# A change to a kernel

A Trainium2 kernel in raw Bass. Each change is traced through the code before it is run; then its result is given, and at the end why.

## The inputs

From the reference program:

~~~python
D_MODEL = 1024
BATCH = 1
SEQ = 256
DEPTH = 2
N_A = DEPTH // 2
N_B = DEPTH - N_A
LRU_WIDTH = D_MODEL
LRU_HEADS = 8
LRU_BLOCK = LRU_WIDTH // LRU_HEADS
LRU_CONV = 4
LRU_C = 8.0
N_HEADS = 8
HEAD_DIM = D_MODEL // N_HEADS
Q_BLOCK = 128
D_FF = 3 * D_MODEL
FFN_CONV = 3
DN_ALPHA = (2 * DEPTH) ** 0.25
DN_BETA = (8 * DEPTH) ** -0.25
LN_EPS = 1e-5
GRID_W = 64
CTX_LEN = 256
A_GROUPS = 4
A_GROUP_DIM = 128
A_WIDTH = A_GROUPS * A_GROUP_DIM
B_WIDTH = 512
CONV_WIDTH = 31
CONV_PAD = (CONV_WIDTH - 1) // 2
AB_IN = A_WIDTH + 2 * B_WIDTH
AB_MIX = A_WIDTH + B_WIDTH
C_HEADS = 4
C_KV_HEADS = 2
C_GROUP = C_HEADS // C_KV_HEADS
C_HEAD_DIM = 128
C_WIDTH = C_HEADS * C_HEAD_DIM
C_KV_WIDTH = C_KV_HEADS * C_HEAD_DIM
D_HEADS = 4
D_NOPE = 128
D_ROPE = 64
D_V = 128
Q_LORA = 384
KV_LORA = 256
D_WIDTH = D_HEADS * D_V
CD_IN = C_WIDTH + 2 * C_KV_WIDTH + Q_LORA + KV_LORA + D_ROPE
CD_MIX = C_WIDTH + D_WIDTH
ROPE_THETA = 10000.0
N_GROUPS = 4
EXPERTS_PER_GROUP = 8
TOP_K = 2
def setup_inputs(seed=0):
    out = dict(first_inputs(seed))
    for name, value in second_inputs(seed + 1).items():
        if name != "x":
            out[name + "_2"] = value
    return out
def setup_inputs(seed=0):
    import zlib
    import numpy as np
    out = dict(_drawn_inputs(seed))
    spreads = {}
    factors = {'lru_b_in': 3.617,
     'lru_conv_b': 4.266,
     'lru_b_gates': 8.0,
     'lru_b_out': 6.014,
     'ffn_conv_b': 6.565,
     'ctx_2': 3.014,
     'norm_mix_g_2': 3.889,
     'conv_b_2': 7.22,
     'conv_norm_g_2': 5.1,
     'q_norm_g_2': 8.0,
     'k_norm_g_2': 8.0,
     'cq_norm_g_2': 8.0,
     'ckv_norm_g_2': 8.0,
     'router_grp_b_2': 8.0,
     'router_exp_b_2': 5.64}
    for name, (base, spread) in spreads.items():
        noise = np.random.default_rng([zlib.crc32(name.encode()), seed]).standard_normal(out[name].shape)
        drawn = base * np.exp(spread * noise) if base else spread * noise
        out[name] = __import__('jax').numpy.asarray(drawn.astype(out[name].dtype))
    for name, factor in factors.items():
        out[name] = (out[name] * factor).astype(out[name].dtype)
    return out
~~~

## The kernel

This version passes the check below. Parts that the changes do not touch are left out, as marked.

~~~python
from contextlib import ExitStack
import numpy as np
import concourse.bass as bass
from concourse import mybir
ALU = mybir.AluOpType
ACT = mybir.ActivationFunctionType
AX = mybir.AxisListType
F32 = mybir.dt.float32
BF16 = mybir.dt.bfloat16
I32 = mybir.dt.int32
ds = bass.ds
P = 128
D = 1024
KT = D // P
S = 256
N2 = 2 * S
NH = 8
FF = 3 * D
CH = 512
# ... lines 20 to 22 left out
MSLOTS = 6
MOD_SLOT = 7
PAIRS = 7
# ... lines 26 to 29 left out
B = 64
NTOK = [2 * S, S]
NBLK = [2 * (((2 * n + NE * B) // B + 1) // 2) for n in NTOK]
# ... lines 33 to 67 left out
    for turn in range(NE // 2):
# ... lines 69 to 121 left out
class Chain:
    def __init__(self, eng, sem):
        self.eng, self.sem, self.n, self.turn, self.per, self.start = eng, sem, 0, None, 0, 0
# ... lines 125 to 128 left out
    def wait(self, n):
# ... lines 130 to 136 left out
        self.turn, self.per, self.start = turn, per, self.n
    def end_loop(self, turns=None):
        assert self.n - self.start == self.per, (self.n - self.start, self.per)
        self.turn = None
        if turns is not None:
            self.n = self.start + self.per * turns
def build(nc, a):
    ctx = ExitStack()
    with ctx:
        def sb(name, shape, dt=F32):
            return ctx.enter_context(nc.sbuf_tensor(name, shape, dt))
        def sem(name):
            return ctx.enter_context(nc.semaphore(name))
# ... lines 150 to 152 left out
        X = sb("X", [P, KT, N2])
        H, S3 = (ring[:, MSLOTS + j, :].rearrange("p (k n) -> p k n", k=KT) for j in range(2))
        S1 = sb("S1", [P, KT, N2])
        S2 = sb("S2", [P, KT, N2])
# ... lines 157 to 159 left out
        modv = sb("modv", [P, 2, 48, 2])
        gsv = sb("gsv", [P, 4, KT, 2])
        cs = sb("cs", [P, 16])
        rw = sb("rw", [P, 2, KT, 36])
        rb = sb("rb", [1, 2, 36])
# ... lines 165 to 171 left out
        T = ctx.enter_context(nc.psum_tensor("T", [P, 8, 512], F32))
        def tabv(name, n, off=0, rows=P):
            return tab[0:rows, TAB[name] + off:TAB[name] + off + n]
        def vc(name, i=0, n=1):
            return vec[:, VEC[name] + i:VEC[name] + i + n]
        ident, ones = tabv("ident", P), tabv("ones", P)
        def flat(t):
            return t[:, :, :].rearrange("p a n -> p (a n)")
        def part(t, off, *dims):
            n = int(np.prod(dims))
            v = flat(t)[:, off:off + n]
            if len(dims) == 2:
                return v.rearrange("p (a b) -> p a b", a=dims[0])
            if len(dims) == 3:
                return v.rearrange("p (a b c) -> p a b c", a=dims[0], b=dims[1])
            return v
# ... lines 188 to 192 left out
        chunks, c0 = [], {}
# ... lines 194 to 222 left out
        def slot(c, k=KT, n=CH):
            return ring[:, slot_of[c], 0:k * n].rearrange("p (k n) -> p k n", k=k)
        def mslot(s, k=KT, n=CH):
            return ring[:, s, 0:k * n].rearrange("p (k n) -> p k n", k=k)
        w_landed = sems("w_landed", SLOTS)
        full, free = sems("bank_full", 4), sems("bank_free", 4)
# ... lines 229 to 235 stand in the diff
                        ("lgT1", 1), ("logit1", 1), ("rows1", 4), ("rank1", 2), ("comb1", 4)]:
            u0[name] = n_units
            n_units += n
        def bank(u, n=2 * S):
            return T[:, u % 4, 0:n]
        def pair(u):
            return T[:, u % 4, :].rearrange("p (a n) -> p a n", a=2)
        def take(pe, u):
            if u >= 4:
                pe.wait_ge(free[u % 4], u // 4)
        def got(eng, u):
            eng.wait_ge(full[u % 4], u // 4 + 1)
        def read(eng, u):
            eng.wait_ge(free[u % 4], u // 4 + 1)
# ... lines 250 to 255 left out
        last_unit = {}
        last_unit.update({
            c0["lru_in"] + j: (u0["lru_x"] + 2 * j + 1 if j < 2 else u0["lru_y1"] + 2 * j - 4) for j in range(4)})
        last_unit.update({c0["gates"]: u0["gates"] + 7})
        last_unit.update({c0["lru_out"] + j: u0["lru_out"] + 2 * j + 1 for j in range(2)})
# ... lines 261 to 267 stand in the diff
        last_unit.update({c0["out_cd"] + j: u0["out_cd"] + 2 * j + 1 for j in range(2)})
        s_const, s_tab, s_late, s_zero = sem("s_const"), sem("s_tab"), sem("s_late"), sem("s_zero")
        s_first = sems("s_first", 4)
        s_cs = sem("s_cs")
        s_sp = sem("s_sp")
        xbr_ready, a_ready = sem("xbr_ready"), sem("a_ready")
        m2_ready, mult_ready, hy_ready = sem("m2_ready"), sem("mult_ready"), sem("hy_ready")
        ln_src, ln_mean, ln_xc, ln_sq, ln_var = sem("ln_src"), sem("ln_mean"), sem("ln_xc"), sem("ln_sq"), sem("ln_var")
        ln_std, ln_nrm, x_ready = sem("ln_std"), sem("ln_nrm"), sem("x_ready")
        f_full, f_id, f_conv, f_gelu = sem("f_full"), sem("f_id"), sem("f_conv"), sem("f_gelu")
        g_ready, g_used = sem("g_ready"), sem("g_used")
        mod_acc_ready, mod_sum, mod_out = sem("mod_acc_ready"), sem("mod_sum"), sem("mod_out")
        f_gate, mod_red = sem("f_gate"), sem("mod_red")
# ... lines 281 to 287 stand in the diff
        act_own, dve_own = sem("act_own"), sem("dve_own")
        s_out = sem("s_out")
        r = {k: sem(k) for k in (
# ... lines 291 to 294 left out
        r["landed"] = {m: sem(f"landed{m}") for m in range(2, MSLOTS)}
        cd_sq, cd_qk, cd_n, cd_rot = sem("cd_sq"), sem("cd_qk"), sem("cd_n"), sem("cd_rot")
        so_a, so_m, so_e, so_n = sem("so_a"), sem("so_m"), sem("so_e"), sem("so_n")
        so_b, so_t, so_c, so_o = sem("so_b"), sem("so_t"), sem("so_c"), sem("so_o")
        spare_landed = sem("spare_landed")
        sc_done = (32 * PAIRS, 16 * (N_MIX + 1), 16 * (N_WIDE + 1))
        LATE, LATE_N = max(NBLK) + 2, max(NBLK) // 2 - 2 * PAIRS
        early_read, early_came = sem("early_read"), sems("early_came", 5)
        part_landed = sems("part_landed", 2)
        block = ctx.enter_context(nc.Block())
# ... lines 305 to 310 stand in the diff
            return float(P) ** -0.5 if n < 8 else 192.0 ** -0.5
        def first_turn(eng, l):
            return 1 + eng.value_load(plan[0:1, 0, 0:1], min_val=NE // 2 - 1, max_val=NBLK[0] // 2 - 1) if l else 0
# ... lines 314 to 328 left out
        zw_at = [v[:, h, 0:CAUSAL] for v, n in ((part(H, 0, 4, 512), 4), (part(S3, 3072, 2, 512), 2),
                                                (part(S1, 0, 2, 512), 2)) for h in range(n)]
        Hx, Hc = part(H, 0, 8, S), part(H, 2048, 8, S)
        rs_ctx = std[:, 0, S:N2]
# ... lines 333 to 339 stand in the diff
        gwT, y_last = part(S1, 0, 512), part(S1, 3072, D)
        g0, g1 = part(H, 0, 4, D), part(S3, 0, 4, D)
        qk, vC, cq = part(S1, 0, 4, 512), part(S1, 2048, 4, 256), part(S1, 3072, 3, S)
# ... lines 343 to 350 left out
        def spare(c):
            if c == 0:
                return X[:, :, S:N2]
# ... lines 354 to 360 stand in the diff
            def released(c):
                for l in range(2):
                    t, j = divmod(c - c0[f"ffn{l}"], 5)
# ... lines 364 to 372 left out
                sp_.wait_ge(full[u % 4], u // 4 + 1)
            def static(c):
# ... lines 375 to 378 left out
                sp_.dma_start(slot(c, k, n), src).then_inc(w_landed[slot_of[c]], 16)
            def ffn(l):
# ... lines 381 to 385 left out
                def load(i, p, j):
# ... lines 387 to 390 left out
                    sp_.dma_start(slot(c, src.shape[1], src.shape[2]), src).then_inc(w_landed[slot_of[c]], 16)
# ... lines 392 to 417 left out
            def moe(l):
# ... lines 419 to 423 left out
                def load(m, w, at=None, sem_=None):
# ... lines 425 to 430 left out
                for m in (3, 4, 5, 2, 0, 1):
                    if l == 0 and m == 0:
                        u = u0["dft2"] + 3
                        sp_.wait_ge(full[u % 4], u // 4 + 1)
# ... lines 435 to 442 left out
                    load(m, weights[m % 3][l][m // 3:m // 3 + 1], sem_=even[m] if m < 2 else None)
                t0 = first_turn(sp_, l)
                if l == 1:
                    sp_.wait_ge(so_a, 16)
                    load_parts(0, 2, 3, part_home[1], part_landed[1])
                for j, u in ((1, (u0["out_ab"] + 7, None)[l]), (0, u0[f"rows{l}"] + 2 * TT[l] - 1)):
                    if u is None:
                        sp_.wait_ge(so_c, 16)
                    else:
                        sp_.wait_ge(full[u % 4], u // 4 + 1)
                    load(j, weights[j][l][2:3], MSLOTS + j, odd[j])
                def expert_of(i, s):
                    at = turn_of_layer(i, t0, l)
# ... lines 456 to 460 left out
                def gate_up_at(e, at, sems_):
                    for j in range(2):
                        load(j, weights[j][l][ds(e, 1)], at + j, sems_[j])
# ... lines 464 to 469 left out
                def refill_in_parts(n, e, at, sems_, read_all):
# ... lines 471 to 479 left out
                def turn(i, at, sems_, first_down=0, parts=(False, False), refill=True, ahead=None, nth_part=None):
                    if refill:
                        gate_up_at(expert_of(i + 1, 0), at, sems_)
                    a0, b0 = expert_of(i, 0), expert_of(i, 1)
                    if nth_part is not None:
                        refill_in_parts(nth_part, b0, 3, (r["landed"][3], r["landed"][4]), 2 * i + 2)
                    else:
                        gate_up(i, b0)
                    if parts[0]:
                        down_rest(i, 0, a0)
                    elif first_down is not None:
                        down(i, 0, a0 if first_down == 0 else expert_of(i + 1, 0))
                    if ahead is not None:
                        refill_in_parts(ahead, expert_of(i + 2, 0), *((MSLOTS, odd) if ahead == 2 else (0, even)), 2 * i + 3)
                    if parts[1]:
                        down_rest(i, 1, b0)
                    else:
                        down(i, 1, b0)
# ... lines 498 to 536 left out
            sp_.dma_start(slot(0)[:, :, half:CH], chunks[0][:, :, half:CH]).then_inc(w_landed[0], 16)
# ... lines 538 to 542 left out
            ffn(1)
            for c in range(c0["in_ab"], c0["in_cd"]): static(c)
            moe(0)
            for c in range(c0["in_cd"], len(chunks)): static(c)
            moe(1)
            for j in range(2):
                sp_.wait_ge(n_nrm, 8 * 4 + 4 * j + 4)
                sp_.dma_start(a["out"].rearrange("(k p) n -> p k n", p=P)[:, 4 * j:4 * j + 4, :],
                              H[:, 4 * j:4 * j + 4, 0:S]).then_inc(s_out, 16)
            sp_.wait_ge(s_out, 32)
        @block.tensor
        def _(pe):
            def landed(c):
                pe.wait_ge(w_landed[slot_of[c]], 16 * nth[c])
            def dense(c, n_tiles, rhs, u, width, k_tiles=KT, n=CH, m0=0, ready=None, each=None):
                w = slot(c, k_tiles, n)
                per = 512 // width
                for m in range(n_tiles):
                    if m % per == 0:
                        take(pe, u + m // per)
                    for k in range(k_tiles):
                        if m == 0 and ready is not None:
                            pe.wait_ge(ready[0], ready[1] + k + 1)
                        if m == 0 and each is not None:
                            each(k)
                        ins = pe.matmul(bank(u + m // per)[:, (m % per) * width:(m % per + 1) * width],
                                        w[:, k, (m0 + m) * P:(m0 + m + 1) * P], rhs(k),
                                        start=(k == 0), stop=(k == k_tiles - 1))
                    if m % per == per - 1 or m == n_tiles - 1:
                        ins.then_inc(full[(u + m // per) % 4], 1)
# ... lines 573 to 582 left out
            def keep_busy(n, bank_=5):
                for _ in range(n):
                    pe.matmul(T[:, bank_, :], zb[:, 0:P], zb[:, :], start=True, stop=True)
# ... lines 586 to 606 left out
            def layer_norm(i):
# ... lines 608 to 614 left out
                if i % 2 == 0:
                    for b in range(4):
                        ins = pe.matmul(T[:, 4 + b, :], zb[:, 0:P], zb[:, :], start=True, stop=False,
                                        skip_group_check=True)
# ... lines 619 to 670 left out
            def norm_sums(r, k_tiles=KT, n=N2, sq=S1, off=0):
                for k in range(k_tiles):
                    if k % 2 == 0:
                        pe.wait_ge(n_sq, nsq0[r] + k // 2 + 1)
                    ins = quarter_sums(sq[:, off + k, 0:n], n, k == 0, k == k_tiles - 1)
                ins.then_inc(n_ms, 1)
            def norm_spread(r, n=N2):
                pe.wait_ge(n_rs, r + 1)
                spread(n).then_inc(n_bc, 1)
            def norm(r, k_tiles=KT, n=N2, sq=S1, off=0):
                norm_sums(r, k_tiles, n, sq, off)
# ... lines 682 to 711 stand in the diff
                take(pe, u)
                pe.matmul(bank(u)[:, 0:tt * NE], tabv("before", P), rt[:, 0:tt * NE], start=True, stop=False,
                          skip_group_check=True)
# ... lines 715 to 717 left out
                ins.then_inc(full[u % 4], 1)
# ... lines 719 to 724 left out
                ins.then_inc(full[u % 4], 1)
# ... lines 726 to 738 left out
            def experts(l):
# ... lines 740 to 798 left out
                def down(i, s, elsewhere=False, home=0, last=True):
# ... lines 800 to 809 left out
                    for f in range(MJ):
                        off = (f % 2) * P + (f // 2) * B
                        for n in range(2):
                            out = T[n * B:(n + 1) * B, 4 + s, :]
                            w = (part_home[l] if f < home else wd)[:, f, n * 512:(n + 1) * 512]
                            if elsewhere:
                                at = 4 * (f % 2) + 2 * n
                                out, w = out.rearrange("p (a n) -> p a n", a=2), spare(f // 2)[:, at:at + 2, :]
# ... lines 818 to 826 stand in the diff
                up(t0, 0, 0, even, 1, in_parts=True)
                pe.wait_ge(r["planned"], l + 1)
                ql = final_turn(pe, l, 0)
                tl = t0 + ql
                in_front = (2 * PAIRS + 1) * l
                def turn(i, at, sems_, nth_, at1, sems1, nth1, elsewhere=False, homes=(0, 0), late=False, first=False,
                         down_early=False, came=(None, None), next_in_parts=False):
                    turn_hidden(i, 0)
                    if first:
                        up(i, 1, at1, sems1, nth1, in_parts=True)
                    turn_tokens(i + 1)
                    if not first:
                        up(i, 1, at1, sems1, nth1, in_parts=not late, came=came[0])
                    down(i, 0, elsewhere, homes[0])
                    turn_hidden(i, 1)
                    if down_early:
                        down(i, 1, home=homes[1])
                    if not late:
                        up(i + 1, 0, at, sems_, nth_, in_parts=next_in_parts, came=came[1])
                    if not down_early:
                        down(i, 1, home=homes[1])
                    if late:
                        up(i + 1, 0, at, sems_, nth_)
                def mixed_turn(i, at, sems_, nth_, nth1, wide=True, wide_next=True, came=None):
# ... lines 851 to 955 left out
            for j in range(2):
                landed(5 + j)
                dense(5 + j, 4, lambda k: kt8(hy, k), u0["lru_out"] + 2 * j, S,
                      ready=(hy_ready, 0) if j == 0 else None)
# ... lines 960 to 964 left out
            for what, h in att_order:
                u = att_u[what, h]
                if what in "kq":
                    if h % 2 == 0:
                        landed(c + "kq".index(what) + h)
                    dense(c + "kq".index(what) + h // 2 * 2, 2, lambda k: x1[:, k, :], u, S, m0=h % 2 * 2,
                          ready=(x_ready, 8) if (what, h) == ("k", 0) else None)
# ... lines 972 to 992 left out
                elif what == "b":
# ... lines 994 to 996 left out
                    ins = pe.matmul(bank(u)[:, S:CAUSAL], tabv("suffix", P), ll[:, S:CAUSAL], start=True, stop=True,
                                    skip_group_check=True)
                else:
                    ww = zw_at[h]
                    pe.matmul(bank(u, S), vv[:, 0, h * P:(h + 1) * P], ww[:, 0:S], start=True, stop=False,
                              skip_group_check=True)
# ... lines 1003 to 1049 left out
            for g in range(4):
# ... lines 1051 to 1053 left out
                for st in range(2):
# ... lines 1055 to 1059 left out
                    ins.then_inc(full[u % 4], 1)
            for g in range(4):
# ... lines 1062 to 1069 left out
                                        tabv("sin_l", S, t * S), start=False, stop=(t == 1))
                ins.then_inc(full[u % 4], 1)
            c, u = c0["out_ab"], u0["out_ab"]
# ... lines 1073 to 1106 stand in the diff
                if t % 2 == 0:
                    take(pe, u + 4 + t // 2)
                for k in range(KT):
                    ins = pe.matmul(pair(u + 4 + t // 2)[:, t % 2, :], H[:, k, t * P:(t + 1) * P],
                                    slot(c + 1)[:, k, 256:512], start=(k == 0), stop=(k == KT - 1))
                if t % 2 == 1:
                    ins.then_inc(full[(u + 4 + t // 2) % 4], 1)
            u = u0["ss_qk"]
            pe.wait_ge(cd_sq, 1)
            for j in range(4):
                take(pe, u + j)
                pe.matmul(bank(u + j), ones, cdsq[:, j, :], start=True, stop=True).then_inc(full[(u + j) % 4], 1)
# ... lines 1119 to 1124 left out
            for j in range(3):
# ... lines 1126 to 1128 left out
                pe.matmul(out, tabv("swap", P), rhs, start=True, stop=True).then_inc(full[(u + j) % 4], 1)
# ... lines 1130 to 1137 left out
            ins.then_inc(full[(u + 1) % 4], 1)
# ... lines 1139 to 1143 left out
            ins.then_inc(full[u % 4], 1)
# ... lines 1145 to 1206 left out
            for t in range(4):
# ... lines 1208 to 1213 left out
                ins.then_inc(full[(u + t) % 4], 1)
# ... lines 1215 to 1244 left out
            weighted(15)
            pe.wait_ge(so_o, 16)
            for j in range(2):
# ... lines 1248 to 1258 stand in the diff
            A = nc.scalar.activation
            def ln_squares(i):
                nc.scalar.preload_act_table(ACT.Sqrt)
# ... lines 1262 to 1267 left out
            def ln_bias(i):
                for k in range(KT):
                    act.wait_ge(ln_nrm, 8 * i + k + 1)
                    A(x1[:, k, :], lns[:, k, :], ACT_F, bias=vc("ln_b", 8 * i + k)).then_inc(x_ready, 1)
# ... lines 1272 to 1290 left out
            def norm_squares(r, src, k_tiles=KT, n=N2, sq=S1, off=0, wait=None):
                for j in range(k_tiles // 2):
                    if wait is not None:
                        wait(2 * j + 1)
                    A(sq[:, off + 2 * j:off + 2 * j + 2, 0:n], src[:, 2 * j:2 * j + 2, 0:n],
                      ACT.Square).then_inc(n_sq, 1)
# ... lines 1297 to 1307 stand in the diff
            def norm(r, src, k_tiles=KT, n=N2, sq=S1, off=0, wait=None, shift=None, table=None):
                nc.scalar.preload_act_table(ACT.Sqrt)
                norm_squares(r, src, k_tiles, n, sq, off, wait)
                norm_root(r, k_tiles, n)
                if table is not None:
                    nc.scalar.preload_act_table(table)
                if shift is not None:
                    norm_shift(shift, n)
            def evac(u, out, n=512, rows=P, in_=None, scale=1.0, func=ACT_F, bias=0.0):
                got(act, u)
                A(out, bank(u, n)[0:rows, :] if in_ is None else in_, func, scale=scale, bias=bias)\
                    .then_inc(free[u % 4], 1)
# ... lines 1320 to 1327 stand in the diff
                act.wait_ge(r["ge"], l + 1)
                A(rt[:, 992:992 + 5 * tt], rt[:, 992:992 + 5 * tt], ACT.Exp).then_inc(r["gx"], 1)
            def experts(l):
# ... lines 1331 to 1376 left out
                def store(q, s):
# ... lines 1378 to 1384 left out
                    at = nc.s_assert_within(q, 2 * PAIRS, NBLK[l] // 2 - 1, skip_runtime_bounds_check_because=
# ... lines 1386 to 1395 left out
                def turn(q):
                    gate(t0 + q, 1)
                    hand_over(q, 0)
                    gate_next(q, False)
                    hand_over(q, 1)
# ... lines 1401 to 1519 left out
            act.wait_ge(u_zero, 1)
# ... lines 1521 to 1533 left out
            for m in range(4):
                got(act, ua + 4 + m)
                A(S1[:, 4 + m, 0:S], pair(ua + 4 + m)[:, 0, :], ACT.Sigmoid).then_inc(x_gate, 1)
# ... lines 1537 to 1544 left out
            for g in range(4):
                evac(u0["dft2"] + g, S1[:, g, :])
            norm(1, S3, 4, sq=S1, off=4, wait=lambda k: act.wait_ge(yc_ready, k + 1), table=ACT.Silu)
# ... lines 1548 to 1557 stand in the diff
            for j in range(2):
                evac(u + 2 + j, qk[:, 2 + j, :])
            read(act, u + 3)
            A(flat(S3)[:, 0:2048], flat(S1)[:, 0:2048], ACT.Square).then_inc(cd_sq, 1)
# ... lines 1562 to 1570 left out
            A(part(S3, 2048, 768), part(S1, 3072, 768), ACT.Square).then_inc(cd_sq, 1)
# ... lines 1572 to 1575 left out
            A(part(S3, 3072, 1024), part(S2, 0, 1024), ACT.Square).then_inc(cd_sq, 1)
# ... lines 1577 to 1598 left out
            for n in range(16):
                if n + 2 < 16:
                    powers(n + 2)
# ... lines 1602 to 1611 stand in the diff
            V = nc.vector
            STT = V.scalar_tensor_tensor
            def layer_norm(i):
# ... lines 1615 to 1625 left out
            def residual(units, i):
                for j, u in enumerate(units):
# ... lines 1628 to 1632 left out
                    ins.then_inc(free[u % 4], 1)
            def ffn(l):
# ... lines 1635 to 1641 left out
                def mod_steps(i, p, nv, first, n):
                    for q in range(first, min(first + n, 16 * nv)):
# ... lines 1644 to 1650 left out
                        else:
                            own.wait(last[j, v])
# ... lines 1653 to 1677 left out
                def turn(i, p, nv, following):
# ... lines 1679 to 1760 left out
            def norm_rs(r, n=N2):
                dve.wait_ge(n_std, r + 1)
                V.reciprocal(std[:, 1, 0:n // 4], std[:, 0, 0:n // 4]).then_inc(n_rs, 1)
# ... lines 1764 to 1775 stand in the diff
                    src = bank(u)[:, v * S:(v + 1) * S] if half_ is None else pair(u)[:, half_, :]
                    ins = STT(out=X[:, k, v * S:(v + 1) * S], in0=src, scalar=modv[:, l, which * 8 + k, v:v + 1],
                              in1=X[:, k, v * S:(v + 1) * S], op0=ALU.mult, op1=ALU.add)
                return ins
            rel = rt[:, 720:728]
            def rows(l, turn, n):
                step = 4 // TT[l]
                for t in range(TT[l]):
# ... lines 1784 to 1786 left out
                    dve.wait_ge(r["oh_own"], (0 if turn is None else turn * 5) + (n + step * (t + 1)))
# ... lines 1788 to 1796 left out
            def route(l):
# ... lines 1798 to 1807 left out
                cnt, nb, ends, st = (rt[:, 752 + 32 * j:784 + 32 * j] for j in range(4))
                bc = lambda x, w: x.to_broadcast([P, tt, w])
# ... lines 1810 to 1816 stand in the diff
                own(STT(out=t4, in0=t4, scalar=-100.0, in1=iota(4), op0=ALU.mult, op1=ALU.add))
                own(V.tensor_reduce(gi_, t4, AX.X, ALU.min))
# ... lines 1819 to 1822 left out
                V.tensor_tensor(ge, G, bc(gm, 4), ALU.subtract).then_inc(free[u % 4], 1)
# ... lines 1824 to 1841 left out
                V.tensor_tensor(onehot[:, 0:tt, :].rearrange("p t (e j) -> p t e j", e=2),
                                tab[:, TAB["iota"] + 1:TAB["iota"] + 1 + B].unsqueeze(1).unsqueeze(1)
                                .to_broadcast([P, tt, 2, B]),
                                slot1.unsqueeze(3).to_broadcast([P, tt, 2, B]), ALU.is_equal).then_inc(r["oh"], 1)
# ... lines 1846 to 1851 left out
                V.tensor_copy(cnt, bank(u + 1, NE)).then_inc(free[(u + 1) % 4], 1)
                own.wait(n1)
                own.wait(n2)
                own(V.tensor_scalar(less, krow, kcol, None, ALU.is_lt))
                V.tensor_reduce(rcol, less, AX.X, ALU.add).then_inc(r["ranked"], 1)
                dve.wait_ge(r["ranked"], l + 1)
                V.tensor_scalar(eq, tabv("order", NE, 0, NE), rcol, None, ALU.is_equal)
                V.tensor_copy(rt[:, 544:544 + n], bank(u, n)).then_inc(free[u % 4], 1)
# ... lines 1860 to 1876 left out
                nx = nb_ - NE
                cmp_ = flat(S1)[0:1, 2048:2048 + nx * NE].rearrange("p (b e) -> p b e", b=nx)
                io = tab[0:1, TAB["iota"]:TAB["iota"] + nb_]
                fl = rt[0:1, 880:880 + nb_ + 1]
                for j in range(1, 3):
                    read(dve, u0[f"rows{l}"] + 2 * tt - j)
                n1 = own.mark(V.tensor_tensor(st, ends, nb, ALU.subtract))
                own(V.tensor_tensor(cmp_, ends[0:1, :].unsqueeze(1).to_broadcast([1, nx, NE]),
                                    io[:, 0:nx].unsqueeze(2).to_broadcast([1, nx, NE]), ALU.is_le))
                own(V.tensor_reduce(fl[:, NE + 1:nb_ + 1].unsqueeze(2), cmp_, AX.X, ALU.add))
                own.mark(V.tensor_scalar(fl[:, NE + 1:nb_ + 1], fl[:, NE + 1:nb_ + 1], float(NE - 1), None, ALU.min))
# ... lines 1888 to 1899 left out
                own.wait(n1)
            def places_of_tokens(l):
# ... lines 1902 to 1916 left out
                own.wait(n1)
                own.mark(V.tensor_reduce(gm, oh1, AX.X, ALU.add))
                own.wait(n2)
# ... lines 1920 to 1944 left out
            def experts(l):
# ... lines 1946 to 1957 left out
                def rows_in_y():
# ... lines 1959 to 1963 left out
                    for k in range(2):
                        at, kept, moved = rt[:, 688 + 4 * k:688 + 4 * k + tt], rt[:, 980:980 + tt], rt[:, 984:984 + tt]
# ... lines 1966 to 2114 left out
            def scales(l):
                for q in range(2 * l, 2 * l + 2):
                    w = q % 2
                    gain = vc(("norm_mix_g", "norm_ffn_g")[w], 8 * l, 8).unsqueeze(2).to_broadcast([P, 8, 2])
# ... lines 2119 to 2162 left out
            def gated_x(m):
# ... lines 2164 to 2166 left out
                V.tensor_tensor(U[:, m, 0, PADC:PADC + S], pair(u)[:, 1, :], S1[:, 4 + m, 0:S], ALU.mult)\
                    .then_inc(free[u % 4], 1)
                read(dve, u)
            def taps(m, t, v0, v1):
# ... lines 2171 to 2174 left out
                else:
                    own.wait(last[m, v0])
# ... lines 2177 to 2205 left out
            dve.wait_ge(n_std, 2)
            V.reciprocal(std[:, 1, 0:P], std[:, 0, 0:P]).then_inc(n_rs, 1)
            dve.wait_ge(n_bc, 2)
# ... lines 2209 to 2223 stand in the diff
                    op0=ALU.mult, op1=ALU.mult))
            STT(out=part(S1, 1024, 1024), in0=part(S1, 1024, 1024), scalar=vc("k_g"), in1=part(S3, 1024, 1024),
# ... lines 2226 to 2228 left out
            for j in range(3):
# ... lines 2230 to 2235 left out
                ins.then_inc(free[(u + j) % 4], 1)
# ... lines 2237 to 2249 left out
            def scaled(j, out):
                u = u0["uq"] + j
                got(dve, u)
                V.tensor_tensor(out.rearrange("p (a n) -> p a n", a=2), pair(u),
                                std[:, 0:1, 0:S].to_broadcast([P, 2, S]), ALU.mult).then_inc(free[u % 4], 1)
# ... lines 2255 to 2271 left out
            V.tensor_tensor(t2, bank(u + 2, S), sin, ALU.mult).then_inc(free[(u + 2) % 4], 1)
            own(V.tensor_copy(kr[:, S:N2], bank(u + 1)[:, S:N2]))
            V.tensor_tensor(kr[:, 0:S], bank(u + 1, S), cos, ALU.mult).then_inc(free[(u + 1) % 4], 1)
# ... lines 2275 to 2305 left out
            for j in range(4):
                u = u0["out_cd"] + j
                got(dve, u)
# ... lines 2309 to 2319 stand in the diff
            for dst_, src in (
                (X[:, :, S:N2], a["ctxT"].rearrange("(k p) n -> p k n", p=P)),
                (rw[:, 0], a["router_w"][0].rearrange("(k p) n -> p k n", p=P)),
# ... lines 2323 to 2327 left out
            pool.memset(flat(S2)[:, 0:4 * 2 * (S + 2 * PADC)], 0.0).then_inc(u_zero, 1)
# ... lines 2329 to 2335 left out
            pool.dma_start(y_rows[NO_ROW:NO_ROW + P].rearrange("p (a n) -> p a n", n=CH // 2),
                           zv.unsqueeze(1).to_broadcast([P, 4, CH // 2])).then_inc(r["zeroed"], 16)
# ... lines 2338 to 2373 left out
def kernel(**inputs):
# ... lines 2375 to 2379 left out
    def tiles(v):
# ... lines 2381 to 2406 left out
~~~

## The check

Each version is built for the chip and then run in the instruction-level simulator with its race detector on. The run must end, and the outputs must be finite and agree with the reference within bounds. A version can fail by a data race, a semaphore race, a deadlock, NaN or inf, wrong values, a read of memory that it has not written, or a refusal by the build. The simulator fills memory that was never written with NaN and refuses most reads of bytes that still belong to an earlier tile.

## Change 1, to the kernel above

~~~diff
--- before.py
+++ after.py
@@ -229,7 +229,7 @@
         u0, n_units = {}, 0
         for name, n in [("lru_x", 4), ("lru_y0", 1), ("gates", 8), ("lru_y1", 3), ("lru_out", 4),
                         ("att", 12 + 3 * NH), ("attn_out", 4), ("in_ab", 12), ("dft1", 8), ("dft2", 4), ("out_ab", 8),
-                        ("lgT0", 1), ("logit0", 1), ("rows0", 8), ("rank0", 2), ("comb0", 8),
+                        ("rows_ctx", 4), ("lgT0", 1), ("logit0", 1), ("rows0", 4), ("rank0", 2), ("comb0", 8),
                         ("in_cd", 6), ("ss_qk", 4), ("in_cd2", 3), ("rope_c", 3), ("in_cd3", 2), ("ss", 2), ("uq", 3),
                         ("ukv_k", 4), ("rope_d", 3), ("ukv_v", 4),
                         ("out_cd", 4),
@@ -261,7 +261,7 @@
         last_unit.update({c0["kqv"] + j: att_u["kqkqvv"[j], (1, 1, 3, 3, 1, 3)[j]] for j in range(6)})
         last_unit.update({c0["attn_out"] + j: u0["attn_out"] + 2 * j + 1 for j in range(2)})
         last_unit.update({c0["in_ab"] + j: u0["in_ab"] + (7, 7, 11)[j] for j in range(3)})
-        last_unit.update({c0["out_ab"] + j: u0["out_ab"] + 4 * j + 3 for j in range(2)})
+        last_unit.update({c0["out_ab"] + j: u0["out_ab"] + 2 * j + 5 for j in range(2)})
         last_unit.update({c0["in_cd"] + j: (u0["in_cd"] + 1, u0["in_cd"] + 5, u0["in_cd2"] + 2, u0["in_cd3"] + 1)[j]
                           for j in range(4)})
         last_unit.update({c0["uq"]: u0["uq"] + 2, c0["ukv"]: u0["ukv_v"] + 3})
@@ -281,7 +281,7 @@
         at_ln, at_l, at_e, at_w0, at_w = sem("at_ln"), sem("at_l"), sem("at_e"), sem("at_w0"), sem("at_w")
         gs_ready = sem("gs_ready")
         c_sq, c_ms, c_std, c_nrm, c_ready = sem("c_sq"), sem("c_ms"), sem("c_std"), sem("c_nrm"), sem("c_ready")
-        u_zero, x_gate = sem("u_zero"), sem("x_gate")
+        u_zero, x_gate, lg_ctx = sem("u_zero"), sem("x_gate"), sem("lg_ctx")
         n_sq, n_ms, n_std, n_nrm, h_ready = sem("n_sq"), sem("n_ms"), sem("n_std"), sem("n_nrm"), sem("h_ready")
         ln_rs, ln_bc, n_rs, n_bc = sem("ln_rs"), sem("ln_bc"), sem("n_rs"), sem("n_bc")
         yc_ready, yn_ready, yb_ready = sem("yc_ready"), sem("yn_ready"), sem("yb_ready")
@@ -305,6 +305,8 @@
         N_CONST, N_LATE = 1, 5
         def head(n):
             return (n // 2, n % 2) if n < 8 else (4 + 2 * ((n - 8) // 4) + n % 2, (n - 8) // 2 % 2)
+        def logits(l):
+            return T[:, 4:4 + TT[l] // 2, :].rearrange("p b (t e) -> p (b t) e", t=2)[:, :, 0:36]
         def score(n):
             return T[:, 4 + n % 4, :]
         def soft_scale(n):
@@ -333,7 +335,8 @@
         U = part(S2, 0, 4, 2, S + 2 * PADC)
         fa = part(H, 0, 4, 4, 256)
         hrow = part(S2, 0, 4, D)
-        lgT = part(S1, 0, 512)[0:36, :]
+        lgT, lgT_ctx = part(S1, 0, S)[0:36, :], part(S1, 0, S)[B:B + 36, :]
+        row_sq = part(S1, 2048, 8, S)
         yb = part(S1, 3072, 2, 512)
         xgT, sg, hm, hT = part(S1, 0, 8, P), part(S1, 1024, 2, 256), part(S1, 1536, 2, 256), part(S1, 2048, 2, 256)
         onehot = part(S1, 2560, 4, P)
@@ -354,7 +357,7 @@
             return tab[:, TAB["dft_d"]:TAB["dft_d"] + 2 * D].rearrange("p (k n) -> p k n", n=S)
         part_home = (tabv("cos_l", D).rearrange("p (f n) -> p f n", f=1), part(S2, 2048, 2, D))
         TT = [NTOK[l] // P for l in range(2)]
-        nsq0 = [0, 4, 6, 10, 14, 18]
+        nsq0 = [0, 4, 6, 10, 14, 18, 22]
         ACT_F = ACT.Identity
         @block.sync
         def _(sp_):
@@ -682,30 +685,40 @@
                 keep_busy(6)
                 norm_spread(r, n)
                 keep_busy(6)
+            def rows_turned(u, j, v):
+                take(pe, u + j)
+                for k in range(4):
+                    t = 2 * v + j // 2
+                    ins = pe.transpose(bank(u + j)[:, k * P:(k + 1) * P],
+                                       H[:, 4 * (j % 2) + k, t * P:(t + 1) * P], ident)
+                ins.then_inc(full[(u + j) % 4], 1)
             def route(l):
                 tt = TT[l]
-                u, n = u0[f"lgT{l}"], tt * P
+                u = u0[f"lgT{l}"]
                 take(pe, u)
-                pe.matmul(bank(u, n)[0:36, :], rb[0:1, l, :], ones[0:1, 0:1].to_broadcast([1, n]), start=True, stop=False)
+                for v in range(tt // 2):
+                    pe.matmul(bank(u, S)[v * B:v * B + 36, :], rb[0:1, l, :], ones[0:1, 0:1].to_broadcast([1, S]),
+                              start=True, stop=False)
                 for k in range(KT):
-                    pe.wait_ge(h_ready, 16 * l + 8 + k + 1)
-                    ins = pe.matmul(bank(u, n)[0:36, :], rw[:, l, k, :], H[:, k, 0:n], start=False, stop=(k == KT - 1))
+                    pe.wait_ge(h_ready, 16 * (l + 1) + k + 1)
+                    for v in range(tt // 2):
+                        ins = pe.matmul(bank(u, S)[v * B:v * B + 36, :], rw[:, l, k, :], H[:, k, v * S:(v + 1) * S],
+                                        start=False, stop=(k == KT - 1))
                 ins.then_inc(full[u % 4], 1)
                 read(pe, u)
+                if l == 0:
+                    pe.wait_ge(lg_ctx, 1)
                 u = u0[f"logit{l}"]
                 take(pe, u)
                 for t in range(tt):
-                    ins = pe.transpose(bank(u)[:, t * 36:(t + 1) * 36], lgT[:, t * P:(t + 1) * P], ident[0:36, 0:36])
+                    at = t // 2 * B
+                    ins = pe.transpose(logits(l)[:, t, :],
+                                       (lgT, lgT_ctx)[t // 2][:, (t % 2) * P:(t % 2 + 1) * P],
+                                       ident[at:at + 36, at:at + 36])
                 ins.then_inc(full[u % 4], 1)
-                for t in range(tt):
-                    for hf in range(2):
-                        u = u0[f"rows{l}"] + 2 * t + hf
-                        take(pe, u)
-                        for k in range(4):
-                            ins = pe.transpose(bank(u)[:, k * P:(k + 1) * P],
-                                               H[:, 4 * hf + k, t * P:(t + 1) * P], ident)
-                        ins.then_inc(full[u % 4], 1)
-                keep_busy(8)
+                for j in range(4):
+                    rows_turned(u0[f"rows{l}"], j, 0)
+                keep_busy(8, 7)
                 pe.wait_ge(r["m_ready"], l + 1)
                 m_ = rt[:, 0:tt * NE].rearrange("p (t e) -> p t e", t=tt)
                 u = u0[f"rank{l}"]
@@ -818,9 +831,8 @@
                             ins = pe.matmul(out, hT[:, s, off:off + B], w, start=(f == 0), stop=(f == MJ - 1))
                     if last:
                         ins.then_inc(r["y_full"], 1)
-                for j in range(1, 5):
-                    if 2 * TT[l] >= j:
-                        read(pe, u0[f"rows{l}"] + 2 * TT[l] - j)
+                for j in range(4):
+                    read(pe, u0[f"rows{l}"] + j)
                 even, odd, second = r["a_even"][2 * l:2 * l + 2], r["a_odd"][2 * l:2 * l + 2], (r["landed"][3], r["landed"][4])
                 turn_tokens(t0, k_sort=(3, 6)[l])
                 sort_tables(l)
@@ -1073,34 +1085,52 @@
             landed(c)
             landed(c + 1)
             read(pe, u0["dft2"] + 3)
-            def out_ab(m, tiles):
-                for k in tiles:
-                    if k >= 4:
-                        pe.wait_ge(yb_ready, k - 3)
-                    rhs = S1[:, k, :] if k < 4 else S3[:, k - 4, :]
-                    ins = pe.matmul(bank(u + m), slot(c + m // 4)[:, k, (m % 4) * P:(m % 4 + 1) * P], rhs,
-                                    start=(k == 0), stop=(k == KT - 1))
+            def out_ab(j, v, tiles, alone):
+                for i in range(2):
+                    m = 2 * j + i
+                    for k in tiles:
+                        if k >= 4:
+                            pe.wait_ge(yb_ready, k - 3)
+                        rhs = (S1[:, k, :] if k < 4 else S3[:, k - 4, :])[:, v * S:(v + 1) * S]
+                        ins = pe.matmul(pair(u + 4 * (1 - v) + j)[:, i, :], slot(c + m // 4)[:, k, (m % 4) * P:(m % 4 + 1) * P],
+                                        rhs, start=(k == 0 and (alone or i == 0)), stop=(k == KT - 1),
+                                        skip_group_check=not alone)
                 return ins
-            for m in range(4):
-                take(pe, u + m)
-                out_ab(m, range(4))
-                if m == 1:
+            def out_of(j, v, tiles, alone):
+                out_ab(j, v, tiles, alone).then_inc(full[(u + 4 * (1 - v) + j) % 4], 1)
+            for j in range(4):
+                take(pe, u + j)
+                out_ab(j, 1, range(4), False)
+                if j == 1:
                     norm_sums(1, 4, sq=S1, off=4)
-                if m == 2:
+                if j == 2:
                     norm_spread(1)
-            for m in range(4):
-                out_ab(m, range(4, 8)).then_inc(full[(u + m) % 4], 1)
-            for m in range(4, 8):
-                take(pe, u + m)
-                out_ab(m, range(8)).then_inc(full[(u + m) % 4], 1)
-            norm(2, sq=S2)
+            for j in range(4):
+                out_of(j, 1, range(4, 8), False)
+            for j in range(4):
+                take(pe, u + 4 + j)
+                out_of(j, 0, range(8), True)
+                if j == 0:
+                    norm_sums(2, n=S, sq=row_sq)
+                if j == 1:
+                    norm_spread(2, n=S)
+            turn = lambda j: rows_turned(u0["rows_ctx"], j, 1)
+            pe.wait_ge(h_ready, 16)
+            turn(0)
+            turn(1)
+            norm_sums(3, n=S, sq=row_sq)
+            turn(2)
+            keep_busy(3)
+            norm_spread(3, n=S)
+            turn(3)
+            keep_busy(3)
             route(0)
             experts(0)
             combine(0)
-            norm(3, sq=S2)
+            norm(4, sq=S2)
             u, c = u0["in_cd"], c0["in_cd"]
             landed(c)
-            dense(c, 4, lambda k: H[:, k, 0:S], u, S, ready=(h_ready, 16))
+            dense(c, 4, lambda k: H[:, k, 0:S], u, S, ready=(h_ready, 24))
             landed(c + 1)
             dense(c + 1, 2, lambda k: H[:, k, :], u + 2, N2)
             for t in range(4):
@@ -1248,11 +1278,11 @@
                 c = c0["out_cd"] + j
                 landed(c)
                 dense(c, 4, lambda k: kt8(oo, k), u0["out_cd"] + 2 * j, S)
-            norm(4, n=S)
+            norm(5, n=S)
             route(1)
             experts(1)
             combine(1)
-            norm(5, n=S, sq=S2)
+            norm(6, n=S, sq=S2)
         @block.scalar
         def _(act):
             own = Chain(act, act_own)
@@ -1297,11 +1327,11 @@
             def norm_root(r, k_tiles=KT, n=N2):
                 act.wait_ge(n_ms, r + 1)
                 A(std[:, 0, 0:n // 4], T[:, 7, 0:n // 4], ACT.Sqrt, scale=1.0 / (k_tiles * P), bias=RMS_EPS).then_inc(n_std, 1)
-            def norm_shift(shift, n=N2, out=H):
+            def norm_shift(shift, n=N2, out=H, v0=0):
                 l, w, q = shift
                 for k in range(KT):
                     act.wait_ge(n_nrm, 8 * q + k + 1)
-                    for v in range(n // S):
+                    for v in range(v0, v0 + n // S):
                         ins = A(out[:, k, v * S:(v + 1) * S], out[:, k, v * S:(v + 1) * S], ACT_F,
                                 bias=modv[:, l, 24 * w + k, v:v + 1])
                     ins.then_inc(h_ready, 1)
@@ -1320,8 +1350,8 @@
             def route(l):
                 tt = TT[l]
                 u = u0[f"lgT{l}"]
-                evac(u, lgT[:, 0:tt * P], in_=bank(u, tt * P)[0:36, :])
-                for j in range(2 * tt):
+                evac(u, lgT, in_=bank(u, S)[0:36, :])
+                for j in range(4):
                     u = u0[f"rows{l}"] + j
                     evac(u, hrow[:, j // 2, :].rearrange("p (k q) -> p k q", k=KT)[:, :, (j % 2) * 64:(j % 2 + 1) * 64],
                          in_=bank(u).rearrange("p (q k) -> p k q", k=KT))
@@ -1548,10 +1578,15 @@
             for m in range(4):
                 act.wait_ge(yn_ready, m + 1)
                 A(S3[:, m, :], S3[:, m, :], ACT.Silu).then_inc(yb_ready, 1)
-            norm(2, X, sq=S2, wait=lambda k: read(act, u0["out_ab"] + k), shift=(0, 1, 1), table=ACT.Exp)
+            norm(2, X[:, :, S:N2], n=S, sq=row_sq, wait=lambda k: read(act, u0["out_ab"] + k // 2))
+            norm_shift((0, 1, 1), n=S, v0=1)
+            norm_squares(3, X, n=S, sq=row_sq, wait=lambda k: read(act, u0["out_ab"] + 4 + k // 2))
+            norm_root(3, n=S)
+            nc.scalar.preload_act_table(ACT.Exp)
+            norm_shift((0, 1, 2), n=S)
             route(0)
             experts(0)
-            norm(3, X, sq=S2, wait=lambda k: read(act, u0["comb0"] + 4 + k // 2), shift=(1, 0, 2))
+            norm(4, X, sq=S2, wait=lambda k: read(act, u0["comb0"] + 4 + k // 2), shift=(1, 0, 3))
             u = u0["in_cd"]
             for j in range(2):
                 evac(u + j, part(S1, 512 * j, 512))
@@ -1602,10 +1637,10 @@
                 if n >= 1:
                     heads_out(n - 1)
             heads_out(15)
-            norm(4, X, n=S, wait=lambda k: read(act, u0["out_cd"] + k // 2), shift=(1, 1, 3), table=ACT.Exp)
+            norm(5, X, n=S, wait=lambda k: read(act, u0["out_cd"] + k // 2), shift=(1, 1, 4), table=ACT.Exp)
             route(1)
             experts(1)
-            norm(5, X, n=S, sq=S2, wait=lambda k: read(act, u0["comb1"] + k // 2))
+            norm(6, X, n=S, sq=S2, wait=lambda k: read(act, u0["comb1"] + k // 2))
         @block.vector
         def _(dve):
             own = Chain(dve, dve_own)
@@ -1764,12 +1799,13 @@
             def norm(r, gain, n=N2, out=H):
                 norm_rs(r, n)
                 norm_scale(r, gain, n, out)
-            def norm_scale(r, gain, n=N2, out=H):
+            def norm_scale(r, gain, n=N2, out=H, v0=0):
                 dve.wait_ge(n_bc, r + 1)
                 for k in range(KT):
-                    for v in range(n // S):
+                    for j in range(n // S):
+                        v = v0 + j
                         ins = STT(out=out[:, k, v * S:(v + 1) * S], in0=X[:, k, v * S:(v + 1) * S],
-                                  scalar=gain(k, v), in1=T[:, 6, v * S:(v + 1) * S], op0=ALU.mult, op1=ALU.mult)
+                                  scalar=gain(k, v), in1=T[:, 6, j * S:(j + 1) * S], op0=ALU.mult, op1=ALU.mult)
                     ins.then_inc(n_nrm, 1)
             def add_gated(u, k, l, which, width, half_=None):
                 for v in range(width // S):
@@ -1810,7 +1846,7 @@
                 iota = lambda w: tab[:, TAB["iota"]:TAB["iota"] + w].unsqueeze(1).to_broadcast([P, tt, w])
                 u = u0[f"logit{l}"]
                 got(dve, u)
-                lgp = bank(u, tt * 36).rearrange("p (t e) -> p t e", t=tt)
+                lgp = logits(l)
                 G, E = lgp[:, :, 0:4], lg[:, :, 4:36]
                 own(V.tensor_reduce(gm, G, AX.X, ALU.max))
                 own(V.tensor_tensor(t4, G, bc(gm, 4), ALU.is_equal))
@@ -2209,15 +2245,41 @@
             for m in range(4):
                 STT(out=S3[:, m, :], in0=S3[:, m, :], scalar=vc("conv_norm_g", m), in1=T[:, 6, :],
                     op0=ALU.mult, op1=ALU.mult).then_inc(yn_ready, 1)
-            for k in range(KT):
-                u = u0["out_ab"] + k
+            def add_mixed(j, v):
+                u = u0["out_ab"] + 4 * (1 - v) + j
                 got(dve, u)
-                add_gated(u, k, 0, 2, N2).then_inc(free[u % 4], 1)
-            norm(2, lambda k, v: gsv[:, 1, k, v:v + 1])
+                for i in range(2):
+                    k = 2 * j + i
+                    ins = STT(out=X[:, k, v * S:(v + 1) * S], in0=pair(u)[:, i, :], scalar=modv[:, 0, 16 + k, v:v + 1],
+                              in1=X[:, k, v * S:(v + 1) * S], op0=ALU.mult, op1=ALU.add)
+                ins.then_inc(free[u % 4], 1)
+            def ctx_row(j):
+                u = u0["rows_ctx"] + j
+                got(dve, u)
+                V.tensor_copy(hrow[:, 2 + j // 2, :].rearrange("p (k q) -> p k q", k=KT)[:, :, (j % 2) * 64:(j % 2 + 1) * 64],
+                              bank(u).rearrange("p (q k) -> p k q", k=KT)).then_inc(free[u % 4], 1)
+            shifts = lambda k, v: gsv[:, 1, k, v:v + 1]
+            for j in range(4):
+                add_mixed(j, 1)
+            add_mixed(0, 0)
+            norm_rs(2, n=S)
+            add_mixed(1, 0)
+            norm_scale(2, shifts, n=S, v0=1)
+            add_mixed(2, 0)
+            add_mixed(3, 0)
+            ctx_row(0)
+            ctx_row(1)
+            norm_rs(3, n=S)
+            ctx_row(2)
+            norm_scale(3, shifts, n=S)
+            ctx_row(3)
+            u = u0["lgT0"]
+            got(dve, u)
+            V.tensor_copy(lgT_ctx, T[B:B + 36, u % 4, 0:S]).then_inc(lg_ctx, 1)
             route(0)
             experts(0)
             combine(0)
-            norm(3, lambda k, v: gsv[:, 2, k, v:v + 1])
+            norm(4, lambda k, v: gsv[:, 2, k, v:v + 1])
             read(dve, u0["ss_qk"] + 3)
             own(V.reciprocal(cdsq, cdsq))
             own(STT(out=part(S1, 0, 1024), in0=part(S1, 0, 1024), scalar=vc("q_g"), in1=part(S3, 0, 1024),
@@ -2309,11 +2371,11 @@
                 for h in range(2):
                     ins = add_gated(u, 2 * j + h, 1, 2, S, h)
                 ins.then_inc(free[u % 4], 1)
-            norm(4, lambda k, v: gsv[:, 3, k, v:v + 1], n=S)
+            norm(5, lambda k, v: gsv[:, 3, k, v:v + 1], n=S)
             route(1)
             experts(1)
             combine(1)
-            norm(5, lambda k, v: vc("final_g", k), n=S)
+            norm(6, lambda k, v: vc("final_g", k), n=S)
         @block.gpsimd
         def _(pool):
             pool.wait_ge(s_tab, 16)
~~~

### Trace

1. Hunks in order.
 - Unit table: `rows_ctx` 4 added, `rows0` goes 8 to 4. `last_unit` of out_ab chunks becomes +5, +7.
 - Semaphore `lg_ctx` added. `logits(l)` is a PSUM view on banks 4 and up. `lgT`, `lgT_ctx`, `row_sq` are views of S1. `nsq0` gains 22.
 - PE: `rows_turned`; `route` splits tokens over partitions 0 and 64; `keep_busy(8, 7)`; `experts` reads rows units 0..3; out_ab is computed by half; norms are renumbered.
 - ACT: `norm_shift` gets v0, four row evacuations, norms 2 and 3 by half, then 4, 5, 6.
 - DVE: `norm_scale` gets v0; `logits`, `add_mixed`, `ctx_row`, `lgT_ctx` copy; norms 4, 5, 6.

2. Unit numbers. The table starts 4+1+8+3+4 = 20, att 12+24 gives 56, attn_out 60, in_ab 72, dft1 80, dft2 84, out_ab 84..91. Then rows_ctx is 92..95, lgT0 is 96, logit0 97, rows0 98..101, rank0 102..103, comb0 104..111. Before the change lgT0 was 92, logit0 93 and rows0 94..101. Everything from rank0 on keeps its number.

3. out_ab. Units 84..87 carry v=1 and 88..91 carry v=0. Chunk 0 holds m 0..3, so j 0 and 1, last read in unit 89 = 84+5; chunk 1 ends at 91 = 84+7. Both match `last_unit`. In the v=1 pass, i=0 starts at k=0 and clears the bank bits; i=1 uses start False, finds clear bits and overwrites, as the Trainium skill's PSUM page states. Later k add. In the v=0 pass i=0 is finished before i=1 starts. The sums hold.

4. Norm counts. `nsq0` is 0, 4, 6, 10, 14, 18, 22: norm 1 has two increments and the others four. h_ready: norm 0 gives 8, norm 2 gives 16, norm 3 gives 24, norm 4 gives 32, norm 5 gives 40. `route(0)` waits 17..24, `route(1)` waits 33..40, the in_cd dense waits 25..32. All agree.

5. Does norm 3 overwrite norm 2's data? ACT squares into `row_sq` again only after `norm_root(2)` waited on n_ms, which follows the PE sums. PE rewrites bank 6 in `norm_spread(3)` after `pe.wait_ge(h_ready, 16)`, which follows the DVE reads of bank 6. `std` is rewritten after ACT waited on n_nrm. Closed.

6. The lgT bank is read by ACT at partitions 0..35 and by DVE at 64..99. Those are quadrants 0 and 1 against 2 and 3, which the Trainium skill's PSUM page allows in one bank at the same time. Unit 96's next bank user is guarded by `read(pe, u)` and `lg_ctx`. The transposes take matching identity blocks at partitions 0 and 64. Closed.

7. Who else computes a rows unit? Suspicion: readers outside the diff that still assume 2*TT units. Three kinds appear. PE `experts` was changed to `for j in range(4)`. SP in `moe` keeps `(0, u0[f"rows{l}"] + 2 * TT[l] - 1)`. DVE keeps `for j in range(1, 3): read(dve, u0[f"rows{l}"] + 2 * tt - j)`. With TT[1] = 2 these give rows1+3 and rows1+2, still right. With TT[0] = 4, SP names unit 98+7 = 105 and DVE names units 105 and 104.

8. Unit 105 is comb0+1, unit 104 is comb0+0. SP executes `sp_.wait_ge(full[1], 27)` (105//4+1 = 27). Bank 1 is filled by 97 (25th) and 101 (26th); the 27th increment comes with unit 105. DVE executes `read(dve, 105)`, that is free[1] >= 27, then free[0] >= 27. Free[0] stands at 25 after unit 96 and 26 after unit 100; the 27th belongs to unit 104. Before the change, 105 and 104 were 101 and 100, the last two rows units.

9. Can units 104 and 105 be filled meanwhile? PE order is `route(0)`, `experts(0)`, `combine(0)`, and the comb0 units belong to the combine. `experts(0)` holds `pe.wait_ge(r["planned"], l + 1)`, and the DVE planning code containing the read of 105 builds the block table (`ends`, `nb`, `fl`) for that plan. DVE itself calls `combine(0)` only after `experts(0)`, so it waits for a bank whose filling needs PE to pass experts, and whose consumption comes later in the program. The cycle is closed on DVE.

10. Second cycle, independent of the first. SP must pass full[1] >= 27 before `load(0, weights[0][l][2:3], MSLOTS, odd[0])` and before every later expert load. PE's `up(i, 1, ...)` for the odd expert needs `a_odd`. PE cannot reach `combine(0)` without those weights. Semaphore full[1] therefore stays at 26. The body of PE's combine is left out, but the only units numbered 104 and 105 are the comb0 ones.

11. A further stale constant: the output DMA waits `n_nrm` at `8 * 4 + 4 * j + 4`, thus 36 and 40. Counts are now norm 0: 8, norm 2: 16, norm 3: 24, norm 4: 32, norm 5: 40, final norm: 41..48. The output DMA could read H before the final norm writes it, with no order between them. That is a data race, but SP reaches it only after `moe(1)`, which lies beyond the stop in `moe(0)`.

12. Weighing. The arithmetic of the halves, the banks and the norm counters holds. The stale rows indices on SP and DVE in layer 0 block on every schedule, before any combine. The unordered output read is real but never reached. The forecast is a hang in the first expert layer, with DVE at free[1] >= 27 and SP at full[1] >= 27.

Verdict before the run: it deadlocks (chance of passing: 3 in 100).

### Result

The version deadlocked.

~~~text
DeadlockException: Deadlock detected!
simulate(): machine quiescent with 5 timeline(s) still parked — deadlock:
  Core 0: ACT waits for DVE, DVE waits for ACT.
  The program has branches, so an instruction said to be still to come may never run.
  Core 0: ACT is stuck at I-9372 (TensorLoad, kernel.py:317): planned (Sem183) is 0 and must be >= 1. DVE I-12694 (TensorCopy, kernel.py:1934) would add 1, but comes 12 instructions after I-12674, where DVE is stuck; 1 more instruction would add to it.
  Core 0: DVE is stuck at I-12674 (EventSemaphore, just before kernel.py:1919): bank_free1 (Sem113) is 26 and must be >= 27. ACT I-9655 (Activation, kernel.py:1348) would add 1, but comes 134 instructions after I-9372, where ACT is stuck; 14 more instructions would add to it.
  Core 0: PE is stuck at I-3995 (TensorLoad, kernel.py:317): planned (Sem183) is 0 and must be >= 1. DVE I-12694 (TensorCopy, kernel.py:1934) would add 1, but comes 12 instructions after I-12674, where DVE is stuck; 1 more instruction would add to it.
  Core 0: PL is stuck at I-13808 (EventSemaphore, just before kernel.py:2408): y_to (Sem203) is 0 and must be >= 1. DVE I-12752 (TensorCopy, kernel.py:1968) would add 1, but comes 44 instructions after I-12674, where DVE is stuck; 1 more instruction would add to it.
  Core 0: SP is stuck at I-358 (DMACopy, kernel.py:432): bank_full1 (Sem109) is 26 and must be >= 27. PE I-5690 (Matmult, kernel.py:919) would add 1, but comes 1467 instructions after I-3995, where PE is stuck; 14 more instructions would add to it.
~~~

## Trying a fix

Steps 7 to 10 found it. DVE at I-12674 is the read of unit 105 (`bank_free1` 26, needs 27); SP at I-358 is the `load` after its `full` wait (`bank_full1` 26, needs 27). PE and ACT lack `planned`. Step 11's stale output wait is the same slip.

~~~diff
--- before.py
+++ after.py
@@ -449,5 +449,5 @@
                     sp_.wait_ge(so_a, 16)
                     load_parts(0, 2, 3, part_home[1], part_landed[1])
-                for j, u in ((1, (u0["out_ab"] + 7, None)[l]), (0, u0[f"rows{l}"] + 2 * TT[l] - 1)):
+                for j, u in ((1, (u0["out_ab"] + 7, None)[l]), (0, u0[f"rows{l}"] + 3)):
                     if u is None:
                         sp_.wait_ge(so_c, 16)
@@ -550,5 +550,5 @@
             moe(1)
             for j in range(2):
-                sp_.wait_ge(n_nrm, 8 * 4 + 4 * j + 4)
+                sp_.wait_ge(n_nrm, 8 * 5 + 4 * j + 4)
                 sp_.dma_start(a["out"].rearrange("(k p) n -> p k n", p=P)[:, 4 * j:4 * j + 4, :],
                               H[:, 4 * j:4 * j + 4, 0:S]).then_inc(s_out, 16)
@@ -1916,5 +1916,5 @@
                 fl = rt[0:1, 880:880 + nb_ + 1]
                 for j in range(1, 3):
-                    read(dve, u0[f"rows{l}"] + 2 * tt - j)
+                    read(dve, u0[f"rows{l}"] + 4 - j)
                 n1 = own.mark(V.tensor_tensor(st, ends, nb, ALU.subtract))
                 own(V.tensor_tensor(cmp_, ends[0:1, :].unsqueeze(1).to_broadcast([1, nx, NE]),
~~~

In layer 0 the waits now name units 101 and 100, so they need 26, which PE and ACT supply before `planned`; layer 1 keeps its numbers. The output waits become 44 and 48, matching six norms of eight increments. The PE transposes of the context rows precede unit 101, so H is free for the load. The remaining risk is a stale count or an overlap in the left-out expert and combine lines, which the hang hid. Chance of passing: 84 in 100.

The patched version passed the check.

The run confirms that the patched version ends with right values, though not on a chip. The patch cures the fault: SP and DVE again wait for the last real rows units. It gives up no part of the change and no overlap, and adds no order beyond what the change needs. No run tested a hunk alone, so the output wait, never reached in the failing run, is mended by the count and not proven separately.

## Why change 1 failed

The rule comes from the code and the message: a wait must not need an increment that its own later work gates. Before the change `rows0` had 8 units and began at 94, so the same formulas gave 101 and 100, its real last units, and the waits were met before the plan was needed. The circle is fixed in program order and semaphore counts, so a chip would hang too, as the Trainium skill's hang page says of unsatisfiable waits.

The trace in hindsight. The forecast was right. Steps 7 to 9 decided it, and the message confirms the DVE and SP values.

Step 10 is false in "`up(i, 1, ...)` for the odd expert needs `a_odd`". The printed loop loads expert 1 into slots 3, 4 and 5 with no `odd` semaphore, while `odd[0]` marks expert 2. Its claim of a second, independent cycle thus rests on left-out lines, and no version with only the DVE line mended was run.

Step 9's body of the combine is also left out, but the message supports the order. Step 11's stale output wait, 36 and 40 against a final norm at 41..48, was never reached.

To carry over. When a change shrinks a group of bank units, recompute on every engine each wait that derives the group's last unit from its old size, and check that the unit named still belongs to the group. When a norm is added, recount the absolute semaphore values awaited after it.
